# A change to a kernel

A Trainium2 kernel in Tile. Each change is traced through the code before it is run; then its result is given, and at the end why.

## The inputs

From the reference program:

~~~python
D_MODEL = 1024
BATCH = 1
SEQ = 1024
DEPTH = 1
CHUNK = 64
D_MIX = D_MODEL
N_MIXERS = 4
GROUP_W = D_MIX // N_MIXERS
POOL_CH = GROUP_W
POOL_WINDOWS = (2, 4, 8, 16)
POOL_GROUPS = len(POOL_WINDOWS)
POOL_GROUP_CH = POOL_CH // POOL_GROUPS
SGU_CH = GROUP_W
SGU_HEADS = 4
SGU_HEAD_CH = SGU_CH // SGU_HEADS
SGU_BLOCK = 128
SCONV_CH = GROUP_W
SCONV_WIDTH = 3
SSD_INNER = GROUP_W
SSD_HEADDIM = 64
SSD_HEADS = SSD_INNER // SSD_HEADDIM
SSD_GROUPS = 2
SSD_STATE = 128
SSD_CONV = 4
SSD_CHUNK = CHUNK
SSD_BC = SSD_GROUPS * SSD_STATE
SSD_CONV_CH = SSD_INNER + 2 * SSD_BC
IN_COLS = POOL_CH + 2 * SGU_CH + 3 * SCONV_CH + 2 * SSD_INNER + 2 * SSD_BC + SSD_HEADS
D_FF = ((8 * D_MODEL + 3 * 256 - 1) // (3 * 256)) * 256
EPS = 1e-6
kernel_name = 'hybrid_parallel_head_group_streaming_encoder'
_first_inputs = setup_inputs
_narrow_inputs = setup_inputs
~~~

The reference program's inputs, by name, type and shape:

~~~text
x: float32 [1, 1024, 1024]
norm_mix_g: float32 [1, 1024]
w_in: float32 [1, 1024, 2564]
pool_w: float32 [1, 4, 64, 64]
pool_b: float32 [1, 256]
pool_scale: float32 [1, 256]
sgu_ln_g: float32 [1, 256]
sgu_ln_b: float32 [1, 256]
sgu_w: float32 [1, 4, 128, 128]
sgu_b: float32 [1, 4, 128]
sconv_w: float32 [1, 3, 256]
ssd_conv_w: float32 [1, 4, 768]
ssd_conv_b: float32 [1, 768]
ssd_dt_bias: float32 [1, 4]
ssd_a_log: float32 [1, 4]
ssd_d: float32 [1, 4]
ssd_norm_g: float32 [1, 256]
w_out: float32 [1, 1024, 1024]
norm_ffn_g: float32 [1, 1024]
w_gate: float32 [1, 1024, 2816]
w_up: float32 [1, 1024, 2816]
w_down: float32 [1, 2816, 1024]
final_norm_g: float32 [1024]
~~~

## The kernel

This version passes the check below. Parts that the changes do not touch are left out, as marked.

~~~python
from contextlib import ExitStack
import concourse.bass as bass
import concourse.tile as tile
from concourse import mybir
from concourse.masks import make_identity
from concourse._compat import with_exitstack
F32 = mybir.dt.float32
F32R = mybir.dt.float32r
I32 = mybir.dt.int32
AF = mybir.ActivationFunctionType
ALU = mybir.AluOpType
P = 128
S = 1024
D = 1024
NK = D // P
NB = S // P
HS = 512
DFF = 2816
NF = DFF // P
EPS = 1e-6
WK = 1040
NH = 4
C_GMIX, C_GFFN, C_GFIN = 0, 8, 16
C_PB, C_PS = 24, 26
C_SCW = 28
C_CW = 34
C_CB = 58
C_NG = 64
C_SGUB = 66
C_INV = 70
NPAR = C_INV + 32
R_LG, R_LB, R_DTB, R_ALOG, R_D = 0, 256, 512, 516, 520
NROW = 524
@with_exitstack
def encoder_kernel(ctx, tc, xT, w_t, w_z, w_vd, w_u, pool_w, sgu_wT, par, row, w_out, w_gate, w_up, w_down, gfin, out):
    nc = tc.nc
    V = nc.vector
    PSUM = bass.MemoryType.PSUM
    const = ctx.enter_context(tc.tile_pool(name="const", bufs=1))
    hl = ctx.enter_context(tc.tile_pool(name="hl", bufs=1))
    acts = ctx.enter_context(tc.tile_pool(name="acts", bufs=8))
    part = const.tile([P, NPAR], F32, name="part")
    nc.sync.dma_start(out=part, in_=par)
    ident = const.tile([P, P], F32, name="ident")
    make_identity(nc, ident)
    tri = const.tile([P, P], F32, name="tri")
    nc.gpsimd.memset(tri, 1.0)
    nc.gpsimd.affine_select(out=tri, in_=tri, compare_op=ALU.is_ge, fill=0.0, base=0,
                            pattern=[[1, P]], channel_multiplier=-1)
    ones = const.tile([P, P], F32, name="ones")
    nc.gpsimd.memset(ones, 1.0)
    warm = const.tile([P, 1], F32, name="warm")
    nc.scalar.activation(out=warm, in_=ones[:, 0:1], func=AF.Square)
    def pc(c):
        return part[:, c:c + 1]
    def rsqrt(pool, x, n, tag):
        y = pool.tile([P, n], F32, name=f"rs_y_{tag}", tag=f"rs_y{n}", bufs=2)
        t = pool.tile([P, n], F32, name=f"rs_t_{tag}", tag=f"rs_t{n}", bufs=2)
        yi, xi = y.bitcast(I32), x.bitcast(I32)
        V.tensor_scalar(out=yi, in0=xi, scalar1=1, scalar2=None, op0=ALU.arith_shift_right)
        V.tensor_scalar(out=yi, in0=yi, scalar1=-1.0, scalar2=float(0x5F3759DF), op0=ALU.mult, op1=ALU.add)
        for _ in range(3):
            V.tensor_tensor(out=t, in0=y, in1=y, op=ALU.mult)
            V.scalar_tensor_tensor(out=t, in0=t, scalar=-0.5, in1=x, op0=ALU.mult, op1=ALU.mult)
            V.scalar_tensor_tensor(out=y, in0=t, scalar=1.5, in1=y, op0=ALU.add, op1=ALU.mult)
        return y
    def mm3(ps, whi, wlo, xhi, xlo, start, stop, skip=False):
        nc.tensor.matmul(ps, whi, xhi, start=start, stop=False, skip_group_check=skip)
        nc.tensor.matmul(ps, whi, xlo, start=False, stop=False, skip_group_check=skip)
        nc.tensor.matmul(ps, wlo, xhi, start=False, stop=stop, skip_group_check=skip)
    def split(src, hi, lo, scale=None, eng=None):
        if scale is None:
            nc.scalar.copy(out=hi, in_=src)
            (eng or V).tensor_tensor(out=lo, in0=src, in1=hi.bitcast(F32), op=ALU.subtract)
        else:
            nc.scalar.mul(out=hi, in_=src, mul=scale)
            V.scalar_tensor_tensor(out=lo, in0=src, scalar=scale, in1=hi.bitcast(F32),
                                   op0=ALU.mult, op1=ALU.subtract)
    def hl_tiles(k, name):
        hi = hl.tile([P, S], F32R, name=f"{name}_hi{k}", tag=f"hi{k}")
        lo = hl.tile([P, S], F32R, name=f"{name}_lo{k}", tag=f"lo{k}")
        return hi, lo
    def inv_rms(pool, psp, tag, qs, name):
        n = qs[0].shape[1] // P
        ps = psp.tile([P, 512], F32, name=f"ps_ss_{name}", tag=tag)
        for b in range(n):
            for i, q in enumerate(qs):
                nc.tensor.matmul(ps[:, b:b + 1], q[:, b * P:(b + 1) * P], ones[:, 0:1],
                                 start=(i == 0), stop=(i == len(qs) - 1))
        ms = pool.tile([P, n], F32, name=f"ms_{name}", tag=f"ms{n}", bufs=2)
        V.tensor_scalar(out=ms, in0=ps[:, :n], scalar1=1.0 / D, scalar2=EPS, op0=ALU.mult, op1=ALU.add)
        return rsqrt(pool, ms, n, name)
    def rows_by_dma(pool, psp, tag, rn, n, out, name):
        pt = psp.tile([P, 512], F32, name=f"ps_rt_{name}", tag=tag)
        nc.tensor.transpose(pt[0:n, 0:P], rn, ident)
        t = pool.tile([n, P], F32, name=f"rt_{name}", tag=f"rt{n}")
        V.tensor_copy(out=t, in_=pt[0:n, 0:P])
        dr = tc.dram_tile([1, n * P], F32, name=f"rd_{name}")
        nc.sync.dma_start(out=dr.rearrange("o (b s) -> (o b) s", b=n), in_=t)
        nc.sync.dma_start(out=out, in_=dr.to_broadcast([P, n * P]))
    mix = [acts.tile([P, S], F32, name=f"mix{i}", tag="act") for i in range(8)]
    with ExitStack() as a:
        wk = a.enter_context(tc.tile_pool(name="wk", bufs=5))
        whl = a.enter_context(tc.tile_pool(name="whl", bufs=4))
        wraw = a.enter_context(tc.tile_pool(name="wraw", bufs=2))
        bt = a.enter_context(tc.tile_pool(name="bt", bufs=1))
        sb = a.enter_context(tc.tile_pool(name="sb", bufs=1))
        psm = a.enter_context(tc.tile_pool(name="psm", bufs=5, space=PSUM))
        pss = a.enter_context(tc.tile_pool(name="pss", bufs=3, space=PSUM))
        def load_w(src, n, name, cuts=None):
            raw = wraw.tile([P, WK], F32, name=f"wr_{name}", tag="wraw")[:, :n]
            nc.sync.dma_start(out=raw, in_=src)
            hi = whl.tile([P, WK], F32R, name=f"wh_{name}", tag="whi")[:, :n]
            lo = whl.tile([P, WK], F32R, name=f"wl_{name}", tag="wlo")[:, :n]
            for c in cuts or (slice(0, n),):
                split(raw[:, c], hi[:, c], lo[:, c])
            return hi, lo
        def nat_weights(src, n, name):
            return [load_w(src[:, j * 4:(j + 1) * 4, :], 4 * n, f"{name}{j}") for j in range(2)]
        rB = bt.tile([P, S], F32, name="rB")
        vnt = bt.tile([P, NB, 256], F32, name="vnt")
        yzt = bt.tile([P, NB, 256], F32, name="yzt")
        xh, xl = [], []
        qa = [rB, yzt[:, 0:4, :].rearrange("p b c -> p (b c)")]
        first_w = None
        for k in range(NK):
            x = mix[k]
# ... lines 128 to 135 left out
        for k in range(NK):
            x = mix[k]
            q = qa[k % 2] if k < 2 else wk.tile([P, WK], F32, name=f"sq{k}", tag="wk")[:, :S]
# ... lines 139 to 141 left out
        rowt = bt.tile([P, NROW], F32, name="rowt")
        nc.sync.dma_start(out=rowt, in_=row.to_broadcast([P, NROW]))
        wTs = bt.tile([P, NH, P], F32, name="wTs")
        nc.sync.dma_start(out=wTs, in_=sgu_wT)
        nc.gpsimd.memset(wTs[64:128, :, 0:64], 0.0)
        pw = bt.tile([P, 2, P], F32, name="pw")
# ... lines 148 to 151 left out
        def proj_T(i, w_=None):
            hi, lo = w_ or load_w(w_t[i], S, f"t{i}")
            ps = [psm.tile([P, HS], F32, name=f"pt{i}_{h}", tag="mm") for h in range(2)]
            for k in range(NK):
                ks = slice(k * P, (k + 1) * P)
                for w1, x1, first, last in ((hi, xh, True, False), (hi, xl, False, False), (lo, xh, False, True)):
                    for h in range(2):
                        nc.tensor.matmul(ps[h], w1[:, ks], x1[k][:, h * HS:(h + 1) * HS],
                                         start=(k == 0 and first), stop=(k == NK - 1 and last))
            return ps
        def evac(ps, out):
            for h in range(2):
                hs = slice(h * HS, (h + 1) * HS)
                V.tensor_tensor(out=out[:, hs], in0=ps[h], in1=rB[:, hs], op=ALU.mult)
        def causal_conv(pre, taps, c0, out):
            nc.scalar.mul(out=out, in_=pre[:, 0:S], mul=pc(c0))
            for t in range(1, taps):
                V.scalar_tensor_tensor(out=out, in0=pre[:, t:t + S], scalar=pc(c0 + t), in1=out,
                                       op0=ALU.mult, op1=ALU.add)
        def proj_N(ws, n, b, name):
            ps = psm.tile([P, HS], F32, name=f"pn_{name}{b}", tag="mm")
            bs = slice(b * P, (b + 1) * P)
            for k in range(NK):
                hi, lo = (w_[:, (k % 4) * n:(k % 4 + 1) * n] for w_ in ws[k // 4])
                mm3(ps[:, :n], xh[k][:, bs], xl[k][:, bs], hi, lo, k == 0, k == NK - 1)
            return ps
        xbc = []
        def ssd_input(i, ps=None):
            ps = ps or proj_T(i)
            pre = wk.tile([P, WK], F32, name=f"pre{i}", tag="wk")
            nc.gpsimd.memset(pre[:, 0:3], 0.0)
            evac(ps, pre[:, 3:3 + S])
            c = wk.tile([P, WK], F32, name=f"cv{i}", tag="wk")[:, :S]
            causal_conv(pre, 4, C_CW + 4 * i, c)
            o = mix[6 + i] if i < 2 else bt.tile([P, S], F32, name=f"xbc{i}")
            nc.scalar.activation(out=o, in_=c, func=AF.Silu, bias=pc(C_CB + i))
            xbc.append(o)
        dt = sb.tile([P, NB, NH], F32, name="dt")
        vn = [vnt[:, b, :] for b in range(NB)]
        mv = sb.tile([P, NB, 2], F32, name="mv")
        first = proj_T(0, first_w)
        pv = [proj_N(wv, 260, b, "v") for b in range(2)]
        rn = inv_rms(sb, pss, "sm", qa, "x")
        for b in range(NB):
# ... lines 196 to 201 left out
            st = sb.tile([P, 6], F32, name=f"st{b}", tag="st", bufs=2)
# ... lines 203 to 206 left out
        mvr = sb.tile([P, NB], F32, name="mvr")
        V.tensor_scalar(out=mvr, in0=mv[:, :, 1], scalar1=EPS, scalar2=None, op0=ALU.add)
# ... lines 209 to 215 left out
        def small(name):
            return sb.tile([P, NB * NH], F32, name=name)
        dtf = dt.rearrange("p b h -> p (b h)")
        e, z, z2, pl, delta, da = (small(n) for n in ("sp_e", "sp_z", "sp_z2", "sp_p", "delta", "da"))
        V.scalar_tensor_tensor(out=e, in0=dtf, scalar=-1.0, in1=dtf, op0=ALU.mult, op1=ALU.min)
        nc.scalar.activation(out=e, in_=e, func=AF.Exp)
        V.tensor_scalar(out=z, in0=e, scalar1=2.0, scalar2=None, op0=ALU.add)
        V.reciprocal(out=z, in_=z)
        V.tensor_tensor(out=z, in0=z, in1=e, op=ALU.mult)
        V.tensor_tensor(out=z2, in0=z, in1=z, op=ALU.mult)
        V.tensor_scalar(out=pl, in0=z2, scalar1=1.0 / 17, scalar2=None, op0=ALU.mult)
        for m in (15, 13, 11, 9, 7, 5, 3):
            V.scalar_tensor_tensor(out=pl, in0=pl, scalar=1.0 / m, in1=z2, op0=ALU.add, op1=ALU.mult)
        V.scalar_tensor_tensor(out=pl, in0=pl, scalar=1.0, in1=z, op0=ALU.add, op1=ALU.mult)
        V.tensor_scalar(out=e, in0=dtf, scalar1=0.0, scalar2=None, op0=ALU.max)
        V.scalar_tensor_tensor(out=delta, in0=pl, scalar=2.0, in1=e, op0=ALU.mult, op1=ALU.add)
        av = sb.tile([P, NH], F32, name="av")
        nc.scalar.activation(out=av, in_=rowt[:, R_ALOG:R_ALOG + 4], func=AF.Exp)
        V.scalar_tensor_tensor(out=da.rearrange("p (b h) -> p b h", h=NH),
                               in0=delta.rearrange("p (b h) -> p b h", h=NH), scalar=-1.0,
                               in1=av.unsqueeze(1).to_broadcast([P, NB, NH]), op0=ALU.mult, op1=ALU.mult)
        acs, ea, te, dec, dte = (small(n) for n in ("acs", "ea", "te", "dec", "dte"))
        last = sb.tile([P, P], F32, name="last")
        V.tensor_copy(out=last, in_=ident[:, P - 1:P].to_broadcast([P, P]))
        ps = pss.tile([P, 512], F32, name="ps_acs", tag="sm")
        nc.tensor.matmul(ps[:, 0:32], tri, da, start=True, stop=True)
        V.tensor_copy(out=acs, in_=ps[:, 0:32])
        ps2 = pss.tile([P, 512], F32, name="ps_end", tag="sm")
        nc.tensor.matmul(ps2[:, 0:32], last, acs, start=True, stop=True)
        nc.scalar.activation(out=dec, in_=ps2[:, 0:32], func=AF.Exp)
        V.tensor_tensor(out=te, in0=ps2[:, 0:32], in1=acs, op=ALU.subtract)
        nc.scalar.activation(out=te, in_=te, func=AF.Exp)
        nc.scalar.activation(out=ea, in_=acs, func=AF.Exp)
        V.tensor_tensor(out=dte, in0=delta, in1=te, op=ALU.mult)
        ps3 = pss.tile([P, 512], F32, name="ps_acsT", tag="sm")
        nc.tensor.transpose(ps3[0:32, 0:P], acs, ident)
        acsT = sb.tile([32, P], F32, name="acsT")
        V.tensor_copy(out=acsT, in_=ps3[0:32, 0:P])
# ... lines 254 to 263 left out
        ss = sb.tile([P, NB * 2], F32, name="ss")
        yz = [yzt[:, b, :] for b in range(NB)]
        def per_head(t, b):
            return t[:, b * NH:(b + 1) * NH].unsqueeze(2).to_broadcast([P, NH, 64])
        def heads(t):
            return t.rearrange("p (h c) -> p h c", h=NH)
        def ssd_block(b, prev):
            bs = slice(b * P, (b + 1) * P)
            E = sb.tile([P, NH, P], F32, name=f"E{b}", tag="E", bufs=2)
# ... lines 273 to 277 left out
            pt = pss.tile([P, 512], F32, name=f"pt_x{b}", tag="sm")
# ... lines 279 to 281 left out
            xb = sb.tile([P, 512], F32, name=f"xb{b}", tag="xb", bufs=2)
            nc.scalar.copy(out=xb, in_=pt)
            pg = pss.tile([P, 512], F32, name=f"pg{b}", tag="sm")
            for g in range(2):
                nc.tensor.matmul(pg[:, g * P:(g + 1) * P], bT[g][:, bs], cT[g][:, bs], start=True, stop=True)
            Gm = sb.tile([P, 2, P], F32, name=f"Gm{b}", tag="Gm", bufs=1)
# ... lines 288 to 291 left out
            xd = sb.tile([P, 256], F32, name=f"xd{b}", tag="xd", bufs=1)
            xe = sb.tile([P, 256], F32, name=f"xe{b}", tag="xe", bufs=1)
            V.tensor_tensor(out=heads(xd), in0=heads(xb[:, 0:256]), in1=per_head(delta, b), op=ALU.mult)
            V.tensor_tensor(out=heads(xe), in0=heads(xb[:, 0:256]), in1=per_head(dte, b), op=ALU.mult)
            py = pss.tile([P, 512], F32, name=f"py{b}", tag="sm")
# ... lines 297 to 307 left out
            if prev is not None:
                yo = sb.tile([P, 256], F32, name=f"yo{b}", tag="yo", bufs=1)
# ... lines 310 to 312 left out
            for g in range(2):
                jk = sb.tile([P, P], F32, name=f"jk{b}{g}", tag="jk", bufs=1)
                nc.scalar.activation(out=jk, in_=y[:, g * P:(g + 1) * P], func=AF.Square,
                                     accum_out=ss[:, 2 * b + g:2 * b + g + 1])
            if b < NB - 1:
                pst = pss.tile([P, 512], F32, name=f"pst{b}", tag="sm")
# ... lines 319 to 321 left out
                new = sb.tile([P, 256], F32, name=f"prev{b}", tag="prev", bufs=2)
# ... lines 323 to 329 left out
        def ssd_end():
            V.tensor_scalar(out=ss, in0=ss, scalar1=1.0 / P, scalar2=EPS, op0=ALU.mult, op1=ALU.add)
            rs = rsqrt(sb, ss, NB * 2, "y")
            for b0 in range(0, NB, 2):
                pt = pss.tile([P, 512], F32, name=f"pty{b0}", tag="sm")
# ... lines 335 to 344 left out
        def gating(wu, b0):
            pt = pss.tile([P, 512], F32, name=f"ptb{b0}", tag="sm")
            for b in (b0, b0 + 1):
                pm = pss.tile([P, 512], F32, name=f"pm{b}", tag="sm")
# ... lines 349 to 351 left out
                mb = sb.tile([P, 256], F32, name=f"mb{b}", tag="mb", bufs=2)
# ... lines 353 to 362 left out
        def pooling(t):
            ps = proj_T(6 + t)
            xp = wk.tile([P, WK], F32, name=f"pp{t}", tag="wk")
# ... lines 366 to 368 left out
            for n, w in enumerate((2, 4) if t == 0 else (2, 4, 8, 16)):
                nxt = wk.tile([P, WK], F32, name=f"ps{t}_{w}", tag="wk")
# ... lines 371 to 384 left out
            for h in range(2):
                pq = pss.tile([P, 512], F32, name=f"pq{t}{h}", tag="sm")
# ... lines 387 to 390 left out
        def conv_c(t):
            gate_c[t] = wk.tile([P, WK], F32, name=f"cc{t}", tag="wk")[:, :S]
            evac(proj_T(8 + 3 * t), gate_c[t])
        def conv_h(t):
            cc = gate_c[t]
            ch = wk.tile([P, WK], F32, name=f"ch{t}", tag="wk")
            nc.gpsimd.memset(ch[:, 0:2], 0.0)
            evac(proj_T(9 + 3 * t), ch[:, 2:2 + S])
            V.tensor_tensor(out=ch[:, 2:2 + S], in0=ch[:, 2:2 + S], in1=cc, op=ALU.mult)
            causal_conv(ch, 3, C_SCW + 3 * t, cc)
            nc.gpsimd.tensor_tensor(out=cc, in0=cc, in1=rB, op=ALU.mult)
        def conv_b(t):
            ps = proj_T(10 + 3 * t)
            for h in range(2):
                hs = slice(h * HS, (h + 1) * HS)
                V.tensor_tensor(out=mix[4 + t][:, hs], in0=ps[h], in1=gate_c[t][:, hs], op=ALU.mult)
        wu = nat_weights(w_u, 256, "u")
        fill = [lambda: (gating(wu, 0), gating(wu, 2)), lambda: (gating(wu, 4), gating(wu, 6)),
                lambda: pooling(0), lambda: pooling(1), lambda: conv_c(0), lambda: conv_h(0),
                lambda: conv_c(1), lambda: conv_h(1)]
# ... lines 411 to 417 left out
    ext = ctx.enter_context(tc.tile_pool(name="ext", bufs=1, reuse_waits="tile"))
    sml = ctx.enter_context(tc.tile_pool(name="sml", bufs=1, reuse_waits="tile"))
    fp = ctx.enter_context(tc.tile_pool(name="fp", bufs=8, space=PSUM, reuse_waits="tile"))
    def bank(name):
        return fp.tile([P, HS], F32, name=name, tag="b")
# ... lines 423 to 427 left out
    T = {}
    def t_tiles(i, j, name):
        if i < 3:
            pool = ext2 if i == 2 else ext
            hi = pool.tile([P, S], F32R, name=f"{name}h{j}", tag=f"eh{i}{j}")
            lo = pool.tile([P, S], F32R, name=f"{name}l{j}", tag=f"el{i}{j}")
            return hi, lo
        return hl_tiles((i - 3) * 2 + j, name)
    def t_set(i, name):
        ts = [t_tiles(i, j, name) for j in range(2)]
        return [tuple(t[:, (kt % 2) * HS:(kt % 2 + 1) * HS] for t in ts[kt // 2]) for kt in range(4)]
    def squares(pool, d, s0, n, qa):
        src = h1[d][:, s0:s0 + n]
        if d < 2:
            nc.scalar.activation(out=qa[d], in_=src, func=AF.Square)
        else:
            q = pool.tile([P, HS], F32, name=f"q_{s0}_{n}_{d}", tag="q", bufs=2)[:, :n]
            nc.scalar.activation(out=q, in_=src, func=AF.Square)
            (V if d % 2 else nc.gpsimd).tensor_tensor(out=qa[d % 2], in0=qa[d % 2], in1=q, op=ALU.add)
    def sums(pool, n, name, tag=None, bufs=1):
        return [pool.tile([P, HS], F32, name=f"qa_{name}{i}", tag=tag or f"qa{i}", bufs=bufs)[:, :n] for i in range(2)]
    h1, rB2 = [], []
    def normed(pool, k, th, name, tag, bufs):
        t = pool.tile([P, HS], F32, name=name, tag=tag, bufs=bufs)
        V.scalar_tensor_tensor(out=t, in0=h1[k][:, th * HS:(th + 1) * HS], scalar=pc(C_GFFN + k), in1=rB2[th],
                               op0=ALU.mult, op1=ALU.mult)
        return t
    def rms_rows(rn2, th):
        r_ = sml.tile([P, HS], F32, name=f"rB2_{th}")
        rows_by_dma(sml, fp, "b", rn2, 4, r_, f"h{th}")
        rB2.append(r_)
    with tc.tile_pool(name="ro", bufs=1, side="right", reuse_waits="tile") as ro:
        wo, qa = [], []
        for th in range(2):
            qa.append(sums(sml, HS, f"h{th}"))
            hs = slice(th * HS, (th + 1) * HS)
            for d in range(NK):
                if th == 0:
                    raw = ro.tile([P, S], F32, name=f"or{d}", tag="raw", bufs=2)
                    nc.sync.dma_start(out=raw, in_=w_out[d])
                    hi = ro.tile([P, S], F32R, name=f"oh{d}")
                    lo = ro.tile([P, S], F32R, name=f"ol{d}")
                    split(raw, hi, lo)
                    wo.append((hi, lo))
                    t = acts.tile([P, S], F32, name=f"h{d}", tag="act")
# ... lines 473 to 482 left out
                if th == 1 and d == 2:
                    rms_rows(rn2, 0)
                    T[1], T[2] = t_set(0, "t1"), t_set(1, "t2")
                    for i in (1, 2):
                        for j in range(4):
                            split(normed(sml, 4 * (i - 1) + j, 0, f"n{i}{j}", "q", 2), *T[i][j])
    NP = NF // 2
    ext2 = ctx.enter_context(tc.tile_pool(name="ext2", bufs=1, reuse_waits="tile"))
    rf = ctx.enter_context(tc.tile_pool(name="rf", bufs=1, reuse_waits="tile"))
    def raw_tile(src, name):
        t = rf.tile([P, HS], F32, name=name, tag="raw", bufs=8)
        if src is not None:
            nc.sync.dma_start(out=t, in_=src)
        return t
    def w_pair(src, name, eng=None, tag="w", bufs=5):
        hi = rf.tile([P, HS], F32R, name=f"{name}h", tag=f"{tag}h", bufs=bufs)
        lo = rf.tile([P, HS], F32R, name=f"{name}l", tag=f"{tag}l", bufs=bufs)
        split(src, hi, lo, eng=eng)
        return hi, lo
    def sg_tile(name):
        return rf.tile([P, HS], F32, name=name, tag="sg", bufs=5)
    def blocks(w, c):
        return [w[2 * c + i][:, j * HS:(j + 1) * HS] for i in range(2) for j in range(2)]
    def minus(eng, out, a_, b_):
        eng.tensor_tensor(out=out, in0=a_, in1=b_, op=ALU.subtract)
    def strassen(w, c, name, done):
        a11, a12, a21, a22 = (raw_tile(s, f"r{name}{c}_{i}") for i, s in enumerate(blocks(w, c)))
        A, B, C, E = (bank(f"p{name}{c}{n}") for n in "ABCE")
        G = nc.gpsimd
        def product(i, src, ps, first, eng=None):
            hi, lo = w_pair(src, f"w{name}{c}_{i}", eng)
            for kt in range(4):
                ks = slice(kt * P, (kt + 1) * P)
                mm3(ps, hi[:, ks], lo[:, ks], *T[i][kt], first and kt == 0, kt == 3, not first)
        product(1, a11, A, True)
        c11 = sg_tile(f"{name}{c}11")
        nc.scalar.copy(out=c11, in_=A)
        product(2, a12, B, True)
        V.tensor_tensor(out=c11, in0=c11, in1=B, op=ALU.add)
        done(0, c11)
        s1, s2 = raw_tile(None, f"s1{name}{c}"), raw_tile(None, f"s2{name}{c}")
        G.tensor_tensor(out=s1, in0=a21, in1=a22, op=ALU.add)
        minus(G, s2, s1, a11)
        minus(G, a21, a11, a21)
        minus(G, a12, a12, s2)
        product(4, a22, C, True)
        product(6, s2, A, False)
        c12 = sg_tile(f"{name}{c}12")
        nc.scalar.copy(out=c12, in_=A)
        product(5, s1, E, True)
        product(7, a21, A, False)
        u3 = sml.tile([P, HS], F32, name=f"u3{name}{c}", tag="q", bufs=2)
        nc.scalar.copy(out=u3, in_=A)
        c22, c21 = sg_tile(f"{name}{c}22"), sg_tile(f"{name}{c}21")
        V.tensor_tensor(out=c22, in0=u3, in1=E, op=ALU.add)
        done(3, c22)
        V.tensor_tensor(out=c21, in0=u3, in1=C, op=ALU.add)
        done(2, c21)
        product(3, a12, E, False)
        V.tensor_tensor(out=c12, in0=c12, in1=E, op=ALU.add)
        done(1, c12)
    def g_split(g):
        return [w_pair(t, f"g{t.name}", tag=f"g{i}", bufs=1) for i, t in enumerate(g)]
    def load_down(c):
        wd = {}
        for dh in range(2):
            for i in range(2):
                f = 2 * c + i
                wd[i, dh] = w_pair(raw_tile(w_down[f * P:(f + 1) * P, dh * HS:(dh + 1) * HS], f"rd{f}{dh}"), f"wd{f}{dh}")
        return wd
    def down(c, gs, wd, d, s0, n):
        ps = bank(f"pd{c}_{s0}_{d}")[:, :n]
        ds_ = slice((d % 4) * P, (d % 4 + 1) * P)
        o = s0 % HS
        for i in range(2):
            hi, lo = gs[2 * i + s0 // HS]
            wh, wl = wd[i, d // 4]
            mm3(ps, wh[:, ds_], wl[:, ds_], hi[:, o:o + n], lo[:, o:o + n], i == 0, i == 1)
        V.tensor_tensor(out=h1[d][:, s0:s0 + n], in0=ps, in1=h1[d][:, s0:s0 + n], op=ALU.add)
    w0 = {}
    for n, (w, i) in enumerate(((w_gate, 0), (w_up, 0), (w_gate, 1), (w_up, 1))):
        for j in range(2):
            m = 2 * n + j
            src = raw_tile(w[i][:, j * HS:(j + 1) * HS], f"r0{m}")
            w0[n, j] = w_pair(src, f"w0{m}", **({} if m < 5 else dict(tag=f"g{m - 5}", bufs=1)))
    g = [None] * 4
    def plain(n, th, ks):
        i, up = n // 2, n % 2
        ps = bank(f"p0{th}{n}")
        for q, k in enumerate(ks):
            hi, lo = w0[n, k // 4]
            cs = slice((k % 4) * P, (k % 4 + 1) * P)
            mm3(ps, hi[:, cs], lo[:, cs], *b_of[th][k // 4][k % 4], q == 0, q == 7)
        if not up:
            g[2 * i + th] = sg_tile(f"g0{i}{th}")
            nc.scalar.activation(out=g[2 * i + th], in_=ps, func=AF.Silu)
        else:
            t = g[2 * i + th]
            V.tensor_tensor(out=t, in0=t, in1=ps, op=ALU.mult)
    b_of = [[T[1], T[2]], None]
    plain(0, 0, range(8))
    rn2 = inv_rms(sml, fp, "b", qa[1], "h1")
# ... lines 585 to 588 left out
    T[3], T[5], T[6], T[4] = t_set(2, "t3"), t_set(3, "t5"), t_set(4, "t6"), t_set(5, "t4")
    b12s = t_set(6, "b12")
    t3f = []
    n12, n22 = [], []
    for j in range(4):
        n12.append(normed(rf, j, 1, f"n12{j}", "raw", 8))
        split(n12[j], *b12s[j])
        n22.append(normed(rf, 4 + j, 1, f"n22{j}", "raw", 8))
        split(n22[j], *T[3][j])
    for j in range(4):
        if j < 2:
            t = rf.tile([P, HS], F32, name=f"t7f{j}", tag=f"g3{'hl'[j]}")
        else:
            t = sml.tile([P, HS], F32, name=f"t7f{j}", tag=f"qa{j - 2}")
        minus(nc.gpsimd, t, n22[j], n12[j])
        t3f.append(t)
        n11 = normed(sml, j, 0, f"n11{j}", "q", 2)
        minus(nc.gpsimd, n11, n12[j], n11)
        split(n11, *T[5][j])
        minus(nc.gpsimd, n12[j], n22[j], n11)
        split(n12[j], *T[6][j])
        n21 = normed(sml, 4 + j, 0, f"n21{j}", "q", 2)
        minus(nc.gpsimd, n21, n21, n12[j])
        split(n21, *T[4][j])
    b_of[1] = [b12s, T[3]]
    for n in range(4):
        plain(n, 1, [0, 4, 1, 5, 2, 6, 3, 7])
    T[7] = t_set(6, "t7")
    for j in range(4):
        split(t3f[j], *T[7][j])
    gs = g_split(g)
    for c in range(1, NP):
        g = [None] * 4
        def gate_done(i, t):
            nc.scalar.activation(out=t, in_=t, func=AF.Silu)
            g[i] = t
        def up_done(i, t):
            nc.gpsimd.tensor_tensor(out=g[i], in0=g[i], in1=t, op=ALU.mult)
        strassen(w_gate, c, "g", gate_done)
        wd = load_down(c - 1)
        for dh in range(2):
            for th in range(2):
                for d in range(4):
                    down(c - 1, gs, wd, dh * 4 + d, th * HS, HS)
        strassen(w_up, c, "u", up_done)
        gs = g_split(g)
    c = NP - 1
    hn = []
    for b in range(NB):
        t = ext.tile([P, S], F32, name=f"hn{b}", tag=f"e{'hl'[b % 2]}{b // 4}{b // 2 % 2}")
# ... lines 639 to 644 left out
    gf = hl.tile([P, S], F32, name="gf", tag="hi4")
    nc.sync.dma_start(out=gf, in_=gfin.to_broadcast([P, S]))
    wd = load_down(c)
    ss = sml.tile([P, 2, NB], F32, name="ssf")
    ms = sml.tile([P, NB], F32, name="msf")
    def block(b):
        bs = slice(b % 4 * P, (b % 4 + 1) * P)
        for q in range(2):
            qs = slice(q * HS, (q + 1) * HS)
            ps = bank(f"pn{b}{q}")
            for i in range(2):
                hi, lo = gs[2 * i + b // 4]
                mm3(ps, hi[:, bs], lo[:, bs], *wd[i, q], i == 0, i == 1)
            V.tensor_tensor(out=hn[b][:, qs], in0=ps, in1=hn[b][:, qs], op=ALU.add)
            jk = sml.tile([P, HS], F32, name=f"jk{b}{q}", tag="q", bufs=2)
            nc.scalar.activation(out=jk, in_=hn[b][:, qs], func=AF.Square, accum_out=ss[:, q, b:b + 1])
    def norm(b0, n):
        bs = slice(b0, b0 + n)
        m = ms[:, bs]
        V.tensor_tensor(out=m, in0=ss[:, 0, bs], in1=ss[:, 1, bs], op=ALU.add)
        V.tensor_scalar(out=m, in0=m, scalar1=1.0 / D, scalar2=EPS, op0=ALU.mult, op1=ALU.add)
        r = rsqrt(sml, m, n, f"f{b0}")
        for b in range(b0, b0 + n):
            for q in range(2):
                t = hn[b][:, q * HS:(q + 1) * HS]
                (V if b == NB - 1 and q else nc.gpsimd).tensor_tensor(out=t, in0=t, in1=gf[:, q * HS:(q + 1) * HS],
                                                                      op=ALU.mult)
        for b in range(b0, b0 + n):
            if b == NB - 1:
                for q in range(2):
                    t = hn[b][:, q * HS:(q + 1) * HS]
                    if q:
                        V.tensor_scalar(out=t, in0=t, scalar1=r[:, b - b0:b - b0 + 1], scalar2=None, op0=ALU.mult)
                    else:
                        nc.scalar.mul(out=t, in_=t, mul=r[:, b - b0:b - b0 + 1])
                    nc.sync.dma_start(out=out[b * P:(b + 1) * P, q * HS:(q + 1) * HS], in_=t)
            else:
                nc.scalar.mul(out=hn[b], in_=hn[b], mul=r[:, b - b0:b - b0 + 1])
                nc.sync.dma_start(out=out[b * P:(b + 1) * P, :], in_=hn[b])
# ... lines 684 to 689 left out
def _layout(i):
# ... lines 691 to 693 left out
    def tiles(m, width):
        k, n = m.shape
        return f(m.reshape(k // P, P, n // width, width).transpose(2, 1, 0, 3))
    def cols(v, n):
        return f(v).reshape(n, P).T
# ... lines 699 to 701 left out
    w_t = np.concatenate([w[:, c_x], w[:, c_bc], w[:, c_pool], *conv], axis=1)
# ... lines 703 to 708 left out
    par = np.concatenate([
        cols(i["norm_mix_g"], 8), cols(i["norm_ffn_g"], 8), cols(i["final_norm_g"], 8),
        cols(i["pool_b"], 2), cols(i["pool_scale"], 2), sc, cw, cols(i["ssd_conv_b"], 6),
        cols(i["ssd_norm_g"], 2), f(i["sgu_b"])[0].T, inv[0], inv[1]], axis=1)
    row = np.concatenate([f(i[n]).reshape(1, -1) for n in
                          ("sgu_ln_g", "sgu_ln_b", "ssd_dt_bias", "ssd_a_log", "ssd_d")], axis=1)
    return {
        "xT": f(f(i["x"])[0].T),
        "w_t": tiles(w_t, P).reshape(14, P, S),
        "w_z": nat(w[:, c_z]),
# ... lines 719 to 724 left out
        "w_out": tiles(f(i["w_out"])[0], P).reshape(NK, P, S),
        "w_gate": tiles(f(i["w_gate"])[0], P).reshape(NF, P, S),
        "w_up": tiles(f(i["w_up"])[0], P).reshape(NF, P, S),
        "w_down": f(i["w_down"])[0],
        "gfin": f(i["final_norm_g"]).reshape(1, D),
    }
def kernel(**inputs):
    import numpy as np
    import concourse.bacc as bacc
    from concourse.bass_utils import run_bass_kernel_spmd
    nc = bacc.Bacc("TRN2", target_bir_lowering=False, num_devices=1, dynamic_dma_scratch_size=256)
    arrays, args = {}, []
    for name, a in _layout(inputs).items():
        arrays[f"in_{name}"] = a
        args.append(nc.dram_tensor(f"in_{name}", a.shape, mybir.dt.from_np(a.dtype), kind="ExternalInput").ap())
    args.append(nc.dram_tensor("out", (S, D), F32, kind="ExternalOutput").ap())
    with tile.TileContext(nc) as tc:
        encoder_kernel(tc, *args)
    r = run_bass_kernel_spmd(nc, [arrays], core_ids=[0])
    return r.results[0]["out"][None]
~~~

## The check

Each version is built for the chip and then run in the instruction-level simulator with its race detector on. The run must end, and the outputs must be finite and agree with the reference within bounds. A version can fail by a data race, a semaphore race, a deadlock, NaN or inf, wrong values, a read of memory that it has not written, or a refusal by the build. The simulator fills memory that was never written with NaN and refuses most reads of bytes that still belong to an earlier tile. Tile gives a tile its slot at its first write; tiles of one tag take their slots in the order in which the code first writes them, while other ready work may be reordered; a deadlock over slots is found when the kernel is built.

## Change 1, to the kernel above

~~~diff
--- before.py
+++ after.py
@@ -17,6 +17,7 @@
 HS = 512
 DFF = 2816
 NF = DFF // P
+NP = NF // 2 - 1
 EPS = 1e-6
 WK = 1040
 NH = 4
@@ -32,7 +33,7 @@
 R_LG, R_LB, R_DTB, R_ALOG, R_D = 0, 256, 512, 516, 520
 NROW = 524
 @with_exitstack
-def encoder_kernel(ctx, tc, xT, w_t, w_z, w_vd, w_u, pool_w, sgu_wT, par, row, w_out, w_gate, w_up, w_down, gfin, out):
+def encoder_kernel(ctx, tc, xT, w_t, w_z, w_vd, w_u, pool_w, sgu_wT, par, row, w_out, w_gate, w_up, w_dp, w_dl, gfin, out):
     nc = tc.nc
     V = nc.vector
     PSUM = bass.MemoryType.PSUM
@@ -43,14 +44,10 @@
     nc.sync.dma_start(out=part, in_=par)
     ident = const.tile([P, P], F32, name="ident")
     make_identity(nc, ident)
-    tri = const.tile([P, P], F32, name="tri")
-    nc.gpsimd.memset(tri, 1.0)
-    nc.gpsimd.affine_select(out=tri, in_=tri, compare_op=ALU.is_ge, fill=0.0, base=0,
-                            pattern=[[1, P]], channel_multiplier=-1)
-    ones = const.tile([P, P], F32, name="ones")
+    ones = const.tile([P, 1], F32, name="ones")
     nc.gpsimd.memset(ones, 1.0)
     warm = const.tile([P, 1], F32, name="warm")
-    nc.scalar.activation(out=warm, in_=ones[:, 0:1], func=AF.Square)
+    nc.scalar.activation(out=warm, in_=ones, func=AF.Square)
     def pc(c):
         return part[:, c:c + 1]
     def rsqrt(pool, x, n, tag):
@@ -85,15 +82,15 @@
         ps = psp.tile([P, 512], F32, name=f"ps_ss_{name}", tag=tag)
         for b in range(n):
             for i, q in enumerate(qs):
-                nc.tensor.matmul(ps[:, b:b + 1], q[:, b * P:(b + 1) * P], ones[:, 0:1],
+                nc.tensor.matmul(ps[:, b:b + 1], q[:, b * P:(b + 1) * P], ones,
                                  start=(i == 0), stop=(i == len(qs) - 1))
         ms = pool.tile([P, n], F32, name=f"ms_{name}", tag=f"ms{n}", bufs=2)
         V.tensor_scalar(out=ms, in0=ps[:, :n], scalar1=1.0 / D, scalar2=EPS, op0=ALU.mult, op1=ALU.add)
         return rsqrt(pool, ms, n, name)
-    def rows_by_dma(pool, psp, tag, rn, n, out, name):
+    def rows_by_dma(pool, psp, tag, rn, n, out, name, rt=None, bufs=1):
         pt = psp.tile([P, 512], F32, name=f"ps_rt_{name}", tag=tag)
         nc.tensor.transpose(pt[0:n, 0:P], rn, ident)
-        t = pool.tile([n, P], F32, name=f"rt_{name}", tag=f"rt{n}")
+        t = pool.tile([n, P], F32, name=f"rt_{name}", tag=rt or f"rt{n}", bufs=bufs)
         V.tensor_copy(out=t, in_=pt[0:n, 0:P])
         dr = tc.dram_tile([1, n * P], F32, name=f"rd_{name}")
         nc.sync.dma_start(out=dr.rearrange("o (b s) -> (o b) s", b=n), in_=t)
@@ -120,6 +117,10 @@
         rB = bt.tile([P, S], F32, name="rB")
         vnt = bt.tile([P, NB, 256], F32, name="vnt")
         yzt = bt.tile([P, NB, 256], F32, name="yzt")
+        tri = bt.tile([P, P], F32, name="tri")
+        nc.gpsimd.memset(tri, 1.0)
+        nc.gpsimd.affine_select(out=tri, in_=tri, compare_op=ALU.is_ge, fill=0.0, base=0,
+                                pattern=[[1, P]], channel_multiplier=-1)
         xh, xl = [], []
         qa = [rB, yzt[:, 0:4, :].rearrange("p b c -> p (b c)")]
         first_w = None
@@ -417,6 +418,7 @@
         conv_b(1)
     ext = ctx.enter_context(tc.tile_pool(name="ext", bufs=1, reuse_waits="tile"))
     sml = ctx.enter_context(tc.tile_pool(name="sml", bufs=1, reuse_waits="tile"))
+    NM = 6
     fp = ctx.enter_context(tc.tile_pool(name="fp", bufs=8, space=PSUM, reuse_waits="tile"))
     def bank(name):
         return fp.tile([P, HS], F32, name=name, tag="b")
@@ -441,11 +443,11 @@
         if d < 2:
             nc.scalar.activation(out=qa[d], in_=src, func=AF.Square)
         else:
-            q = pool.tile([P, HS], F32, name=f"q_{s0}_{n}_{d}", tag="q", bufs=2)[:, :n]
+            q = pool.tile([P, HS], F32, name=f"q_{s0}_{n}_{d}", tag="m", bufs=NM)[:, :n]
             nc.scalar.activation(out=q, in_=src, func=AF.Square)
             (V if d % 2 else nc.gpsimd).tensor_tensor(out=qa[d % 2], in0=qa[d % 2], in1=q, op=ALU.add)
-    def sums(pool, n, name, tag=None, bufs=1):
-        return [pool.tile([P, HS], F32, name=f"qa_{name}{i}", tag=tag or f"qa{i}", bufs=bufs)[:, :n] for i in range(2)]
+    def sums(name):
+        return [sml.tile([P, HS], F32, name=f"qa_{name}{i}", tag="m", bufs=NM) for i in range(2)]
     h1, rB2 = [], []
     def normed(pool, k, th, name, tag, bufs):
         t = pool.tile([P, HS], F32, name=name, tag=tag, bufs=bufs)
@@ -453,13 +455,13 @@
                                op0=ALU.mult, op1=ALU.mult)
         return t
     def rms_rows(rn2, th):
-        r_ = sml.tile([P, HS], F32, name=f"rB2_{th}")
-        rows_by_dma(sml, fp, "b", rn2, 4, r_, f"h{th}")
+        r_ = sml.tile([P, HS], F32, name=f"rB2_{th}", tag="m", bufs=NM)
+        rows_by_dma(sml, fp, "b", rn2, 4, r_, f"h{th}", "m", NM)
         rB2.append(r_)
     with tc.tile_pool(name="ro", bufs=1, side="right", reuse_waits="tile") as ro:
         wo, qa = [], []
         for th in range(2):
-            qa.append(sums(sml, HS, f"h{th}"))
+            qa.append(sums(f"h{th}"))
             hs = slice(th * HS, (th + 1) * HS)
             for d in range(NK):
                 if th == 0:
@@ -485,86 +487,133 @@
                     T[1], T[2] = t_set(0, "t1"), t_set(1, "t2")
                     for i in (1, 2):
                         for j in range(4):
-                            split(normed(sml, 4 * (i - 1) + j, 0, f"n{i}{j}", "q", 2), *T[i][j])
-    NP = NF // 2
+                            split(normed(sml, 4 * (i - 1) + j, 0, f"n{i}{j}", "m", NM), *T[i][j])
+    NR, NW = 5, 4
     ext2 = ctx.enter_context(tc.tile_pool(name="ext2", bufs=1, reuse_waits="tile"))
     rf = ctx.enter_context(tc.tile_pool(name="rf", bufs=1, reuse_waits="tile"))
     def raw_tile(src, name):
-        t = rf.tile([P, HS], F32, name=name, tag="raw", bufs=8)
+        t = rf.tile([P, HS], F32, name=name, tag="raw", bufs=NR)
         if src is not None:
             nc.sync.dma_start(out=t, in_=src)
         return t
-    def w_pair(src, name, eng=None, tag="w", bufs=5):
+    def w_pair(src, name, eng=None, tag="w", bufs=NW):
         hi = rf.tile([P, HS], F32R, name=f"{name}h", tag=f"{tag}h", bufs=bufs)
         lo = rf.tile([P, HS], F32R, name=f"{name}l", tag=f"{tag}l", bufs=bufs)
         split(src, hi, lo, eng=eng)
         return hi, lo
     def sg_tile(name):
-        return rf.tile([P, HS], F32, name=name, tag="sg", bufs=5)
+        return sml.tile([P, HS], F32, name=name, tag="m", bufs=NM)
     def blocks(w, c):
         return [w[2 * c + i][:, j * HS:(j + 1) * HS] for i in range(2) for j in range(2)]
     def minus(eng, out, a_, b_):
         eng.tensor_tensor(out=out, in0=a_, in1=b_, op=ALU.subtract)
-    def strassen(w, c, name, done):
+    def strassen(w, c, name, done, between):
         a11, a12, a21, a22 = (raw_tile(s, f"r{name}{c}_{i}") for i, s in enumerate(blocks(w, c)))
-        A, B, C, E = (bank(f"p{name}{c}{n}") for n in "ABCE")
+        A, B, E = (bank(f"p{name}{c}{n}") for n in "ABE")
         G = nc.gpsimd
-        def product(i, src, ps, first, eng=None):
-            hi, lo = w_pair(src, f"w{name}{c}_{i}", eng)
+        last, steps = {}, [iter(())]
+        def product(i, src, ps):
+            hi, lo = w_pair(src, f"w{name}{c}_{i}")
+            first = id(ps) not in last
+            last[id(ps)] = i
             for kt in range(4):
                 ks = slice(kt * P, (kt + 1) * P)
                 mm3(ps, hi[:, ks], lo[:, ks], *T[i][kt], first and kt == 0, kt == 3, not first)
-        product(1, a11, A, True)
-        c11 = sg_tile(f"{name}{c}11")
-        nc.scalar.copy(out=c11, in_=A)
-        product(2, a12, B, True)
-        V.tensor_tensor(out=c11, in0=c11, in1=B, op=ALU.add)
+                if kt % 2:
+                    next(steps[0], None)
+        def part(n):
+            t = sg_tile(f"{name}{c}{n}")
+            nc.scalar.copy(out=t, in_=A)
+            return t
+        def plus(t, ps):
+            V.tensor_tensor(out=t, in0=t, in1=ps, op=ALU.add)
+        product(1, a11, A)
+        c11 = part(11)
+        product(2, a12, B)
+        plus(c11, B)
         done(0, c11)
         s1, s2 = raw_tile(None, f"s1{name}{c}"), raw_tile(None, f"s2{name}{c}")
         G.tensor_tensor(out=s1, in0=a21, in1=a22, op=ALU.add)
         minus(G, s2, s1, a11)
         minus(G, a21, a11, a21)
         minus(G, a12, a12, s2)
-        product(4, a22, C, True)
-        product(6, s2, A, False)
-        c12 = sg_tile(f"{name}{c}12")
-        nc.scalar.copy(out=c12, in_=A)
-        product(5, s1, E, True)
-        product(7, a21, A, False)
-        u3 = sml.tile([P, HS], F32, name=f"u3{name}{c}", tag="q", bufs=2)
-        nc.scalar.copy(out=u3, in_=A)
-        c22, c21 = sg_tile(f"{name}{c}22"), sg_tile(f"{name}{c}21")
-        V.tensor_tensor(out=c22, in0=u3, in1=E, op=ALU.add)
+        product(6, s2, A)
+        c12 = part(12)
+        steps[0] = between(0)
+        next(steps[0])
+        product(5, s1, E)
+        product(7, a21, A)
+        c22 = part(22)
+        plus(c22, E)
         done(3, c22)
-        V.tensor_tensor(out=c21, in0=u3, in1=C, op=ALU.add)
-        done(2, c21)
-        product(3, a12, E, False)
-        V.tensor_tensor(out=c12, in0=c12, in1=E, op=ALU.add)
+        steps[0] = between(1)
+        next(steps[0])
+        product(4, a22, A)
+        done(2, A)
+        product(3, a12, E)
+        plus(c12, E)
         done(1, c12)
-    def g_split(g):
-        return [w_pair(t, f"g{t.name}", tag=f"g{i}", bufs=1) for i, t in enumerate(g)]
-    def load_down(c):
-        wd = {}
-        for dh in range(2):
-            for i in range(2):
-                f = 2 * c + i
-                wd[i, dh] = w_pair(raw_tile(w_down[f * P:(f + 1) * P, dh * HS:(dh + 1) * HS], f"rd{f}{dh}"), f"wd{f}{dh}")
-        return wd
-    def down(c, gs, wd, d, s0, n):
-        ps = bank(f"pd{c}_{s0}_{d}")[:, :n]
-        ds_ = slice((d % 4) * P, (d % 4 + 1) * P)
-        o = s0 % HS
-        for i in range(2):
-            hi, lo = gs[2 * i + s0 // HS]
-            wh, wl = wd[i, d // 4]
-            mm3(ps, wh[:, ds_], wl[:, ds_], hi[:, o:o + n], lo[:, o:o + n], i == 0, i == 1)
-        V.tensor_tensor(out=h1[d][:, s0:s0 + n], in0=ps, in1=h1[d][:, s0:s0 + n], op=ALU.add)
+    def g_split(g, c):
+        g11, g12, g21, g22 = g
+        X = {}
+        def put(i, src):
+            X[i] = w_pair(src, f"x{c}_{i}", tag=f"g{i - 1}", bufs=1)
+        put(1, g11)
+        put(2, g21)
+        t1, t2 = sg_tile(f"xt1{c}"), sg_tile(f"xt2{c}")
+        minus(V, t1, g12, g11)
+        minus(V, t2, g22, t1)
+        put(6, t2)
+        put(5, t1)
+        minus(V, g12, g22, g12)
+        put(7, g12)
+        minus(V, g21, g21, t2)
+        put(4, g21)
+        put(3, g22)
+        return X
+    AT = {1: 0, 2: 1, 4: 2, 7: 3, 5: 4, 6: 5, 3: 6}
+    def down(c, X, dp):
+        R = rf.tile([P, 7, P], F32, name=f"rd{c}{dp}", tag="rd")
+        nc.sync.dma_start(out=R[:, 0:4, :], in_=w_dp[c, dp])
+        G = nc.gpsimd
+        a = [R[:, i, :] for i in range(7)]
+        G.tensor_tensor(out=a[4], in0=a[3], in1=a[2], op=ALU.add)
+        minus(G, a[5], a[4], a[0])
+        minus(G, a[3], a[0], a[3])
+        minus(G, a[6], a[1], a[5])
+        hi = rf.tile([P, 7, P], F32R, name=f"dh{c}{dp}", tag="dh")
+        lo = rf.tile([P, 7, P], F32R, name=f"dl{c}{dp}", tag="dl")
+        split(R, hi, lo)
+        A, B, E = (bank(f"pd{c}{dp}{n}") for n in "ABE")
+        def product(i, ps, first):
+            mm3(ps, hi[:, AT[i], :], lo[:, AT[i], :], *X[i], first, True, not first)
+        def add(d, th, ps):
+            t = h1[d][:, th * HS:(th + 1) * HS]
+            V.tensor_tensor(out=t, in0=ps, in1=t, op=ALU.add)
+        product(1, A, True)
+        add(dp, 0, A)
+        product(2, B, True)
+        add(dp, 0, B)
+        product(5, E, True)
+        yield
+        product(6, A, False)
+        add(dp, 1, A)
+        yield
+        product(7, A, False)
+        add(dp + 4, 1, A)
+        add(dp + 4, 1, E)
+        yield
+        product(4, A, False)
+        add(dp + 4, 0, A)
+        yield
+        product(3, E, False)
+        add(dp, 1, E)
     w0 = {}
     for n, (w, i) in enumerate(((w_gate, 0), (w_up, 0), (w_gate, 1), (w_up, 1))):
         for j in range(2):
             m = 2 * n + j
             src = raw_tile(w[i][:, j * HS:(j + 1) * HS], f"r0{m}")
-            w0[n, j] = w_pair(src, f"w0{m}", **({} if m < 5 else dict(tag=f"g{m - 5}", bufs=1)))
+            w0[n, j] = w_pair(src, f"w0{m}", **({} if m < NW else dict(tag=f"g{m - NW}", bufs=1)))
     g = [None] * 4
     def plain(n, th, ks):
         i, up = n // 2, n % 2
@@ -591,23 +640,20 @@
     t3f = []
     n12, n22 = [], []
     for j in range(4):
-        n12.append(normed(rf, j, 1, f"n12{j}", "raw", 8))
+        n12.append(normed(rf, j, 1, f"n12{j}", "raw", NR))
         split(n12[j], *b12s[j])
-        n22.append(normed(rf, 4 + j, 1, f"n22{j}", "raw", 8))
+        n22.append(normed(rf, 4 + j, 1, f"n22{j}", "raw", NR))
         split(n22[j], *T[3][j])
     for j in range(4):
-        if j < 2:
-            t = rf.tile([P, HS], F32, name=f"t7f{j}", tag=f"g3{'hl'[j]}")
-        else:
-            t = sml.tile([P, HS], F32, name=f"t7f{j}", tag=f"qa{j - 2}")
+        t = rf.tile([P, HS], F32, name=f"t7f{j}", tag=f"g{5 + j // 2}{'hl'[j % 2]}")
         minus(nc.gpsimd, t, n22[j], n12[j])
         t3f.append(t)
-        n11 = normed(sml, j, 0, f"n11{j}", "q", 2)
+        n11 = normed(sml, j, 0, f"n11{j}", "m", NM)
         minus(nc.gpsimd, n11, n12[j], n11)
         split(n11, *T[5][j])
         minus(nc.gpsimd, n12[j], n22[j], n11)
         split(n12[j], *T[6][j])
-        n21 = normed(sml, 4 + j, 0, f"n21{j}", "q", 2)
+        n21 = normed(sml, 4 + j, 0, f"n21{j}", "m", NM)
         minus(nc.gpsimd, n21, n21, n12[j])
         split(n21, *T[4][j])
     b_of[1] = [b12s, T[3]]
@@ -616,23 +662,24 @@
     T[7] = t_set(6, "t7")
     for j in range(4):
         split(t3f[j], *T[7][j])
-    gs = g_split(g)
-    for c in range(1, NP):
+    X = g_split(g, 0)
+    for c in range(1, NP + 1):
         g = [None] * 4
         def gate_done(i, t):
-            nc.scalar.activation(out=t, in_=t, func=AF.Silu)
-            g[i] = t
+            if i == 2:
+                g[i] = sg_tile(f"g{c}21")
+                nc.scalar.activation(out=g[i], in_=t, func=AF.Silu)
+            else:
+                nc.scalar.activation(out=t, in_=t, func=AF.Silu)
+                g[i] = t
         def up_done(i, t):
-            nc.gpsimd.tensor_tensor(out=g[i], in0=g[i], in1=t, op=ALU.mult)
-        strassen(w_gate, c, "g", gate_done)
-        wd = load_down(c - 1)
-        for dh in range(2):
-            for th in range(2):
-                for d in range(4):
-                    down(c - 1, gs, wd, dh * 4 + d, th * HS, HS)
-        strassen(w_up, c, "u", up_done)
-        gs = g_split(g)
-    c = NP - 1
+            (V if i in (1, 2) else nc.gpsimd).tensor_tensor(out=g[i], in0=g[i], in1=t, op=ALU.mult)
+        strassen(w_gate, c, "g", gate_done, lambda i: down(c - 1, X, i))
+        strassen(w_up, c, "u", up_done, lambda i: down(c - 1, X, 2 + i))
+        if c < NP:
+            X = g_split(g, c)
+        else:
+            gs = [w_pair(t, f"x{c}_{i}", tag=f"g{i}", bufs=1) for i, t in enumerate(g)]
     hn = []
     for b in range(NB):
         t = ext.tile([P, S], F32, name=f"hn{b}", tag=f"e{'hl'[b % 2]}{b // 4}{b // 2 % 2}")
@@ -644,7 +691,10 @@
         hn.append(t)
     gf = hl.tile([P, S], F32, name="gf", tag="hi4")
     nc.sync.dma_start(out=gf, in_=gfin.to_broadcast([P, S]))
-    wd = load_down(c)
+    wd = {}
+    for q in range(2):
+        for i in range(2):
+            wd[i, q] = w_pair(raw_tile(w_dl[i, :, q * HS:(q + 1) * HS], f"rl{i}{q}"), f"wl{i}{q}", tag=f"g{4 + 2 * i + q}" if i + q < 2 else "w", bufs=1 if i + q < 2 else NW)
     ss = sml.tile([P, 2, NB], F32, name="ssf")
     ms = sml.tile([P, NB], F32, name="msf")
     def block(b):
@@ -656,7 +706,7 @@
                 hi, lo = gs[2 * i + b // 4]
                 mm3(ps, hi[:, bs], lo[:, bs], *wd[i, q], i == 0, i == 1)
             V.tensor_tensor(out=hn[b][:, qs], in0=ps, in1=hn[b][:, qs], op=ALU.add)
-            jk = sml.tile([P, HS], F32, name=f"jk{b}{q}", tag="q", bufs=2)
+            jk = sml.tile([P, HS], F32, name=f"jk{b}{q}", tag="m", bufs=NM)
             nc.scalar.activation(out=jk, in_=hn[b][:, qs], func=AF.Square, accum_out=ss[:, q, b:b + 1])
     def norm(b0, n):
         bs = slice(b0, b0 + n)
@@ -712,6 +762,7 @@
         cols(i["ssd_norm_g"], 2), f(i["sgu_b"])[0].T, inv[0], inv[1]], axis=1)
     row = np.concatenate([f(i[n]).reshape(1, -1) for n in
                           ("sgu_ln_g", "sgu_ln_b", "ssd_dt_bias", "ssd_a_log", "ssd_d")], axis=1)
+    w_d = f(i["w_down"])[0].reshape(NF, P, D)
     return {
         "xT": f(f(i["x"])[0].T),
         "w_t": tiles(w_t, P).reshape(14, P, S),
@@ -725,7 +776,8 @@
         "w_out": tiles(f(i["w_out"])[0], P).reshape(NK, P, S),
         "w_gate": tiles(f(i["w_gate"])[0], P).reshape(NF, P, S),
         "w_up": tiles(f(i["w_up"])[0], P).reshape(NF, P, S),
-        "w_down": f(i["w_down"])[0],
+        "w_dp": f(w_d[:NF - 2].reshape(NP, 2, P, 2, 4, P).transpose(0, 4, 2, 3, 1, 5)[:, :, :, [0, 0, 1, 1], [0, 1, 1, 0]]),
+        "w_dl": w_d[NF - 2:],
         "gfin": f(i["final_norm_g"]).reshape(1, D),
     }
 def kernel(**inputs):
~~~

### Trace

1. The hunks in order.
- `NP = NF // 2 - 1` = 10, now global; `w_down` becomes `w_dp` and `w_dl`.
- `tri` leaves `const`; `ones` shrinks to [P, 1]; `warm` and `inv_rms` read it whole.
- `rows_by_dma` takes a tag and a buffer count.
- `tri` is rebuilt in `bt`, same GpSimd lines.
- `NM = 6`: tiles `q`, `qa`, `rB2`, `rt_h`, `normed(sml, ...)`, `sg_tile`, `jk` all move to tag "m" of `sml`, six slots.
- `NR, NW = 5, 4`: tag "raw" of `rf` goes from 8 to 5 slots, "wh"/"wl" from 5 to 4.
- `strassen` uses banks A, B, E and drives a generator `between`.
- `g_split` forms seven pairs on tags g0 to g6; `down` becomes a Strassen generator with tags "rd", "dh", "dl" and three banks.
- `w0` pairs m = 4 to 7 take tags g0 to g3.
- `n12`, `n22` stay on "raw", now with `NR`; `t7f` moves to g5 and g6.
- The main loop runs c = 1 to 10; the last chunk gives `gs` on g0 to g3.
- `wd` takes g4, g6, g5 and "w"; `_layout` builds `w_dp`, `w_dl`.

2. `ones` and `tri`. The printed uses of `ones` need one column; uses in the left-out lines cannot be checked. `tri` is written by memset and `affine_select` before its reader `nc.tensor.matmul(ps[:, 0:32], tri, da, ...)`, which lies inside the life of `bt`. Tile orders that read after both writes.

3. Tag "m" in the `ro` loop, six slots. At th = 0 `qa_h0` takes two and each `q` passes through a third. At th = 1 `qa_h10` and `qa_h11` are written at d = 0 and 1. Even with `qa_h0` still held that makes four, and `q` at d = 2 frees after its add. In `rms_rows` the tile `r_` is created first but `rt` is written first (`V.tensor_copy(out=t, ...)`), then `r_` by DMA: six at worst. `rt` frees after its store, so the `normed` tiles find a slot. This stage closes on the count.

4. Tags "raw" and "w" in the `w0` loop. Each `r0{m}` is read only by its own `split`, whose outputs are four "w" slots (m = 0 to 3, `NW = 4`) and g0 to g3 (m = 4 to 7). All eight pairs fit, so every raw slot is free again before `n12`.

5. Tag "raw" in the first `n12`/`n22` loop, five slots. The writes in code order: `n120`, `n220`, `n121`, `n221`, `n122`, `n222`, `n123`, `n223`, eight tiles. The old count of 8 matched exactly. After `n122` all five slots are taken. Can one of them free before `n222` is written? The last readers are all in the second loop:
- `n22[j]`: `minus(nc.gpsimd, t, n22[j], n12[j])` and `minus(nc.gpsimd, n12[j], n22[j], n11)`.
- `n12[j]`: `split(n12[j], *T[6][j])` and `minus(nc.gpsimd, n21, n21, n12[j])`.
These come later in the code, but Tile may move ready work ahead. So the question is whether trip j = 0 of the second loop can run without `n222`.

6. Inputs of trip j = 0. `t7f0` takes tag `g5h`, unused so far, hence free. `n110` and `n210` need "m" slots. `T[5]` = `t_set(3)` is `hl_tiles(0)`, `(1)`; `T[6]` is tiles 2, 3; `T[4]` is tiles 4, 5; `b12s` is tiles 6, 7. Their earlier holders belong to the mix stage and do not wait on "raw". `T[5][0]` and `T[5][1]` are halves of one tile, with no later-loop dependency. Only the "m" slots remain in question.

7. Tag "m" at that point. Held: `rB2_0` (read by `n11`, `n21` up to j = 3) and `rB2_1` (read by `n123`, `n223`). `plain(0, 0, range(8))` writes `g[0]` through `sg_tile`, now on "m". Lines 585 to 588 are left out. The printed `plain(1, 1)` and `plain(3, 1)` multiply `g[1]`, `g[3]` only, and `g_split` reads `g[0]` and `g[2]`, with the printed th = 0 call covering n = 0 alone. Taking `g[2]` as also written earlier, the held tiles are `rB2_0`, `rB2_1`, `g[0]`, `g[2]`: four. `qa_h1` frees after `inv_rms`, `rt_h1` after its store. Two slots are left.

8. Trip j = 0 by hand. `n110` takes a fifth slot; `minus(n11, n12[0], n11)`, `split` into `T[5][0]`, `minus(n12[0], n22[0], n11)` frees `n220` and `n110`. `n210` takes a slot; `minus(n21, n21, n12[0])` and the split into `T[6][0]` free `n120`. Then `n222` and `n123` get slots, trip j = 1 frees two more, `n223` follows. With reordering of ready work the eight tiles pass through five slots; this suspicion closes on the two spare "m" slots.

9. After the loop: `plain(0, 1)` writes `g[1]`, `plain(2, 1)` writes `g[3]`; both `rB2` free after j = 3. `g_split` holds four g tiles plus `t1`, `t2`: six, fits. `put(6)` on g5 and `put(7)` on g6 follow the splits of `t3f`; g0 to g3 free after `plain(3, 1)`.

10. Tag "raw" in `strassen`: `a11`, `a12`, `a21`, `a22`, `s1`, `s2`, six tiles, five slots. The four DMAs take four, `s1` the fifth. `s2` needs one to free. `minus(G, s2, s1, a11)` writes `s2` and reads `a11` and `s1`, so neither can give way. `a12` is read by `minus(G, a12, a12, s2)`, which needs `s2`. `a22` is last read by `product(4, a22, A)`. `a21` is read by `product(7, a21, A)`.

11. Can `product(7)` or `product(4)` run before `s2`? Each first makes `w_pair` on "wh"/"wl". The code writes those tags in the order 1, 2, 6, 5, 7, 4, 3, and tiles of one tag are first written in code order. Pair 6 is `split(s2, ...)`. The splits of `a21` (pair 7) and `a22` (pair 4) therefore wait for pair 6, which waits for `s2`, which waits for a "raw" slot held by `a11`, `s1`, `a12`, `a21` or `a22`. None frees. The passing code had 8 slots and split `a22` before `s2`. The cycle arises at c = 1 in `strassen(w_gate, ...)` on every schedule.

12. Remaining places, briefly. Each generator gets five `next` calls plus one that exhausts it or enough to reach `product(3, E)`: `between(0)` gets 1 + 2 + 2 = 5, matching four yields and the tail; `between(1)` likewise. Banks: three for `strassen` plus three per `down`, within 8. `add` and `plus` read one PSUM input on VectorE; `up_done` sends i = 2 (bank A) to VectorE, not GpSimd. `add(dp, 1, A)` after `product(6)` adds P1 + P6 as intended. The SBUF total cannot be formed from the printed lines.

13. Weighing. The `n12`/`n22` loop survives only through reordering and two spare "m" slots. The six live "raw" tiles in `strassen` against `NR = 5` form a certain cycle, found when the kernel is built. An SBUF refusal is possible but not shown. The forecast is a deadlock over slots.

Verdict before the run: it deadlocks (chance of passing: 3 in 100).

### Result

The version deadlocked.

~~~text
DeadlockException: Deadlock detected!
Tile gf_8453 (needed by I-8454, InstDMACopy from kernel.py::693) is waiting for a slot of tag 'hi4' of pool 'hl' (bufs=1); all of that tag's slots are held by t4_hi4_3285.
Tile s2g1_3585 (needed by I-3587, InstTensorTensor from kernel.py::509) is waiting for a slot of tag 'raw' of pool 'rf' (bufs=5); all of that tag's slots are held by rg1_0_3537, rg1_1_3539, rg1_2_3541, rg1_3_3543, s1g1_3584.
Tile rd03_3910 (needed by I-3911, InstDMACopy from kernel.py::577) is waiting for a slot of tag 'rd' of pool 'rf' (bufs=1); all of that tag's slots are held by rd02_3833.
Tile dh02_3839 (needed by I-3841, InstTensorCopy from kernel.py::70) is waiting for a slot of tag 'dh' of pool 'rf' (bufs=1); all of that tag's slots are held by dh01_3691.
If the tiles on a line above must be live at the same time, raise bufs= for their tag or give some of them another tag.
  line 793, in kernel: with tile.TileContext(nc) as tc:
~~~

## Trying a fix

Steps 10 and 11 found this fault: `s2g1_3585` waits on tag 'raw' (bufs=5), held by `rg1_0` to `rg1_3` and `s1g1`. Forming `a11 - a21` first leaves `a11` dead after `s2`, so `s2` can overwrite it; five slots then suffice.

~~~diff
--- before.py
+++ after.py
@@ -533,10 +533,10 @@
         plus(c11, B)
         done(0, c11)
-        s1, s2 = raw_tile(None, f"s1{name}{c}"), raw_tile(None, f"s2{name}{c}")
+        s1 = raw_tile(None, f"s1{name}{c}")
         G.tensor_tensor(out=s1, in0=a21, in1=a22, op=ALU.add)
-        minus(G, s2, s1, a11)
         minus(G, a21, a11, a21)
-        minus(G, a12, a12, s2)
-        product(6, s2, A)
+        minus(G, a11, s1, a11)
+        minus(G, a12, a12, a11)
+        product(6, a11, A)
         c12 = part(12)
         steps[0] = between(0)
~~~

Four loaded blocks and `s1` fill exactly five raw slots, and no sixth tile is asked for. The in-place subtraction waits for the split of `a11` and gives the same values. The waits on `hi4`, `rd` and `dh` lie downstream. Tag "m" peaks at six and PSUM stays within eight banks. The space total is unchanged, but left-out lines and the unexecuted down products remain risks. Chance of passing: 85 in 100.

The patched version passed the check.

The pass confirms that five "raw" slots are enough once `s2` overwrites `a11`, and that the waits on `hi4`, `rd` and `dh` went with the stall; it was not run on a chip. The patch cures the fault for the check and keeps `NR = 5`. It adds waits: `minus(G, a11, s1, a11)` waits for the split of `a11` for `product(1, a11, A)`, the split for `product(6, a11, A)` now also waits for `minus(G, a21, a11, a21)`, and `a11` keeps its slot until that split and `minus(G, a12, a12, a11)` are done.

## Why change 1 failed

The deciding rule, from the check's description, is that tiles of one tag are first written in code order: on "wh"/"wl" it puts the splits of `a21` and `a22` behind the split of `s2`. The counts come from the code. Before the change `bufs=8` on "raw" held the same six tiles, with two slots to spare. The old code also had `product(4, a22, C, True)` before the product of `s2`, so `a22` could free its slot first. The change took away both: it lowered the count to five and moved that product behind `product(6, s2, A)`.

On a chip. The build stops while the instructions are being ordered, so no program exists and nothing reaches a chip.

The trace in hindsight. Steps 10 and 11 decided it, and both hold. Step 12 is loosely worded where it offers "five `next` calls plus one that exhausts it" as one alternative: there are five in all, 1 + 2 + 2, as it then counts, and the fifth exhausts the generator. Step 13 asks too much where it says that the `n12`/`n22` loop survives only with two spare "m" slots: by the order in step 8, `n110` frees before `n210` has to be written, so one would do. Step 6 (earlier holders of the `hl` tags) and step 7 (`g[2]` written earlier) rested on left-out lines. The stall in the first `strassen` shows that the `n12`/`n22` loop got through five slots, as step 8 held. The SBUF doubt of step 13 was not what stopped the build, and the patched version passed with the same tags and buffer counts.

To carry over. When a change lowers `bufs` of a tag, or moves a reader that used to free one of its slots, count at each first write the tiles of that tag still to be read. For each holder, check whether its last reader depends on the new tile, directly or through the code order of first writes on another tag.
